# A change to a kernel

A Trainium2 kernel in Tile. Each change is traced through the code before it is run; then its result is given, and at the end why.

## The inputs

From the reference program:

~~~python
D_MODEL = 1024
BATCH = 1
SEQ = 256
DEPTH = 2
N_META = 16
HEAD_DIM = 64
N_Q_HEADS = 8
N_KV_HEADS = 2
GROUP = N_Q_HEADS // N_KV_HEADS
ATTN_WIDTH = N_Q_HEADS * HEAD_DIM
KV_WIDTH = N_KV_HEADS * HEAD_DIM
WINDOW = 128
BLOCK = 128
CONV_CH = D_MODEL // 2
CONV_WIDTH = 31
N_BUCKETS = 32
MAX_DISTANCE = 128
D_FF = 2816
N_EXPERTS = 8
TOP_K = 2
D_EXPERT = 1408
N_DENSE = (DEPTH + 1) // 2
N_MOE = DEPTH // 2
ALPHA = (2 * DEPTH) ** 0.25
BETA = (8 * DEPTH) ** -0.25
LN_EPS = 1e-5
Q_END = ATTN_WIDTH
K_END = Q_END + KV_WIDTH
V_END = K_END + KV_WIDTH
GLU_END = V_END + 2 * CONV_CH
GA_END = GLU_END + D_MODEL
GC_END = GA_END + D_MODEL
IN_WIDTH = GC_END
GRID_W = 64
CTX_LEN = 256
N_MIXERS = 2
N_HEADS = 16
HEAD_DIM_2 = D_MODEL // N_HEADS
NA_KH = 8
NA_KW = 16
NA_QCB = NA_KW
NA_KCB = 2 * NA_KW
WA_KV_HEADS = 4
WA_GROUPS = N_HEADS // WA_KV_HEADS
WA_WINDOW = 128
WA_BLOCK = 128
FFN_RES = 0.5
ROPE_BASE = 10000.0
N_MOD = 9
ALPHA_2 = (2 * DEPTH) ** 0.25
NEG_INF = -1e30
def setup_inputs(seed=0):
    out = dict(first_inputs(seed))
    for name, value in second_inputs(seed + 1).items():
        if name != "x":
            out[name + "_2"] = value
    return out
def setup_inputs(seed=0):
    import zlib
    import numpy as np
    out = dict(_drawn_inputs(seed))
    spreads = {}
    factors = {'conv_b': 4.659,
     'conv_ln_g': 14.112,
     'conv_ln_b': 26.286,
     'sinks': 23.664,
     'ctx_2': 121.39,
     'b_mod_2': 7.934,
     'na_rpb_2': 64.0,
     'wa_sinks_2': 143.894,
     'rel_bias': 2.817,
     'c_ctx_2': 3.21}
    for name, (base, spread) in spreads.items():
        noise = np.random.default_rng([zlib.crc32(name.encode()), seed]).standard_normal(out[name].shape)
        drawn = base * np.exp(spread * noise) if base else spread * noise
        out[name] = __import__('jax').numpy.asarray(drawn.astype(out[name].dtype))
    for name, factor in factors.items():
        out[name] = (out[name] * factor).astype(out[name].dtype)
    return out
~~~

## The kernel

This version passes the check below. Parts that the changes do not touch are left out, as marked.

~~~python
import functools
import itertools
import math
from contextlib import ExitStack, contextmanager, nullcontext
import numpy as np
import concourse.bass as bass
import concourse.tile as tile
from concourse import mybir
from concourse._compat import with_exitstack
from concourse.masks import make_identity
F32 = mybir.dt.float32
F32R = mybir.dt.float32r
# ... lines 13 to 15 left out
OP = mybir.AluOpType
PSUM = bass.MemoryType.PSUM
AX = mybir.AxisListType.X
P = 128
D = 1024
KD = D // P
SEQ = 256
N_META = 16
L = N_META + SEQ
CTX = 256
W2 = SEQ + CTX
LAT, CT = N_META, L
WID = 2 * L
NH1, NKV1 = 8, 2
NH2, NKV2 = 16, 4
HD = 64
WINDOW = 128
CONV_CH = 512
KC = CONV_CH // P
CONV_W = 31
PAD = CONV_W - 1
N_BUCKETS = 32
D_FF = 2816
NE = 8
D_EXP = 1408
GRID_W = 64
# ... lines 42 to 47 stand in the diff
       ("ln_g_2", 6 * D), ("ln_b_2", 6 * D)]
ALPHA = 4 ** 0.25
EPS = 1e-5
FFN_RES = 0.5
NEG = -1e30
NMOD = 9
WB = L + P
TOK1 = [(0, 16), (16, 128), (144, 128)]
# ... lines 56 to 58 left out
def shape_constants():
    c = {}
    d = np.arange(L)
# ... lines 62 to 65 left out
    onehot[bucket, L - 1 - d] = 1.0
# ... lines 67 to 80 left out
    col = np.where((j >= ws) & (j < ws + NA_KW), 0.0, -NEG).astype(np.float32)
    c["mask2"] = np.tile(col, (1, 6))
# ... lines 83 to 89 left out
    n = HD // 4
# ... lines 91 to 93 left out
    for i in range(P):
        dd = i % HD
        pos = (t // GRID_W if dd < HD // 2 else t % GRID_W).astype(np.float32)
        ang = (pos * inv[dd % n]).astype(np.float32)
        cs[i, :SEQ], cs[i, SEQ:] = np.cos(ang), np.sin(ang)
        if dd % (HD // 2) < n:
            rot[i + n, i] = -1.0
        else:
            rot[i - n, i] = 1.0
    c["rope"] = cs
    c["rot"] = rot
    tri = np.ones((P, 2 * P), np.float32)
# ... lines 106 to 111 stand in the diff
    def __init__(self, ctx, tc, a):
        self.tc, self.nc, self.a = tc, tc.nc, a
        self.cp = ctx.enter_context(tc.tile_pool(name="const", bufs=1))
        self.raws = ctx.enter_context(tc.tile_pool(name="raws", bufs=1))
        self.wp = ctx.enter_context(tc.tile_pool(name="weights", bufs=1))
        self.ps = ctx.enter_context(tc.tile_pool(name="psum", bufs=2, space=PSUM))
        self.px = None
# ... lines 119 to 125 stand in the diff
    @contextmanager
    def weights(self, parts):
        with ExitStack() as es:
            if parts > 2:
                wx = es.enter_context(self.pool("wx"))
                self.turns = itertools.cycle([(self.wp, 2), (wx, parts - 2)] + [(self.wp, 2)] * (parts == 3))
            else:
                self.turns = itertools.cycle([(self.wp, 2)])
            yield
    def unit(self, src, kc, ncol):
        nc = self.nc
        raw = self.raws.tile([P, kc, ncol], F32, name="raw", tag="raw", bufs=4)
        nc.sync.dma_start(out=raw, in_=src)
        wp, bufs = next(self.turns)
        w = wp.tile([P, 2, kc, ncol], F32R, name="wt", tag="wt", bufs=bufs)
        nc.scalar.activation(w[:, 0], raw, AF.Copy)
        nc.vector.tensor_sub(w[:, 1], raw, w[:, 0])
        return w[:, 0], w[:, 1]
    def wslice(self, w, k0, kc, c0, n):
        return w[k0 * P:(k0 + kc) * P, c0:c0 + n].rearrange("(k p) n -> p k n", p=P)
    def mm_ps(self):
        return self.pm.tile([P, 512], F32, name="mm", tag="mm", bufs=self.nmm)
    def tr_ps(self):
        return self.ps.tile([P, 512], F32, name="tr", tag="tr", bufs=2)
    def x_ps(self, tag, bufs=1):
        return self.px.tile([P, 512], F32, name=tag, tag=tag, bufs=bufs)
    def back_ps(self):
        return self.x_ps(*next(self.backs)) if self.backs else self.tr_ps()
    def s_ps(self):
        return self.x_ps("sc", self.nsc)
    def pv_ps(self):
        return self.x_ps("pv", self.npv)
    def wm_ps(self):
        return self.x_ps("wm")
    @contextmanager
    def main_banks(self, n):
        self.nmm = n
        with self.pool(f"mm{n}", space=PSUM) as self.pm:
            yield
    @contextmanager
    def banks(self, name):
        with self.pool(name, space=PSUM) as self.px:
            yield
    def mm3(self, out, hi, lo, uh, ul, first, last):
        nc = self.nc
        nc.tensor.matmul(out, hi, uh, start=first, stop=False)
        nc.tensor.matmul(out, hi, ul, start=False, stop=False)
        nc.tensor.matmul(out, lo, uh, start=False, stop=last)
    def prod(self, w, m, u, c0, n, kc, ku=0):
        pt = self.mm_ps()
        hi, lo = w
        for k in range(kc):
# ... lines 178 to 190 stand in the diff
        if scale == 1.0:
            nc.vector.tensor_sub(lo, src, hi)
        else:
            nc.vector.scalar_tensor_tensor(lo, src, scale, hi, op0=OP.mult, op1=OP.subtract)
    def stats(self, src, n, f):
        st = self.ln.tile([P, 2, 6], F32, name="st", tag="st", bufs=4)
        for i in range(f // 512):
            self.nc.vector.bn_stats(out=st[:n, i], in_=src(i))
        return st
    def moments(self, st, n, f):
        nc = self.nc
        mv = self.ln.tile([P, 3], F32, name="mv", tag="mv", bufs=4)
        nc.vector.bn_aggr(out=mv[:n, 0:2], in_=st[:n, :f // 512].rearrange("p a b -> p (a b)"))
        nc.vector.tensor_scalar(mv[:n, 1:2], mv[:n, 1:2], EPS, None, op0=OP.add)
        nc.gpsimd.tensor_tensor(mv[:n, 2:3], mv[:n, 1:2], self.mhalf[:n], op=OP.pow)
        return mv
    def center(self, xt, mv, n, f):
        nc = self.nc
        nc.vector.tensor_scalar(xt[:n, :f], xt[:n, :f], mv[:n, 0:1], mv[:n, 2:3],
                                op0=OP.subtract, op1=OP.mult)
    def to_tokens(self, r, cols, n, kc):
        nc = self.nc
        xt = self.ln.tile([P, kc * P], F32, name="xt", tag="xt", bufs=self.xtb)
        pts = []
        for h in range(kc // 4):
            pt = self.tr_ps()
            for k in range(4):
                nc.tensor.transpose(pt[:n, k * P:(k + 1) * P], r[:, 4 * h + k, cols:cols + n], self.ident)
            nc.scalar.activation(xt[:n, h * 512:(h + 1) * 512], pt[:n], AF.Copy)
            pts.append(pt)
        st = self.stats(lambda i: pts[i][:n], n, kc * P)
        self.center(xt, self.moments(st, n, kc * P), n, kc * P)
        return xt
    def to_features(self, xs, toks, kc, evac, later=None):
        b0 = toks[0][0]
        tot = toks[-1][0] + toks[-1][1] - b0
# ... lines 227 to 239 left out
    def norm(self, r, c0, toks, evac, kc=KD):
        xs = []
        for t0, n in toks:
            xs.append(self.to_tokens(r, c0 + t0, n, kc))
        self.to_features(xs, toks, kc, *(evac if isinstance(evac, tuple) else (evac,)))
        return xs
# ... lines 246 to 248 left out
        def evac(k, pt):
            t = self.ln.tile([P, 272], F32, name="ut", tag="ut", bufs=2)[:, :n]
            nc.scalar.activation(t, pt, AF.Identity, scale=g[:, k:k + 1], bias=b[:, k:k + 1])
            nc.vector.tensor_copy(u[0][:, k, sl], t)
            nc.vector.tensor_sub(u[1][:, k, sl], t, u[0][:, k, sl])
# ... lines 254 to 259 left out
    def consts(self):
        self.ident = self.cp.tile([P, P], F32, name="ident")
# ... lines 262 to 264 left out
    def params(self):
# ... lines 266 to 273 left out
        self.sk1 = cp.tile([P, 2, NH1], F32, name="sk1")
# ... lines 275 to 279 left out
    def scaled_params(self, pool):
        nc, a = self.nc, self.a
        hc = self.cp.tile([P, 2, 2, KC], F32, name="hc")
        self.half = hc
        for i in range(2):
            for j, nm in enumerate(("conv_ln_g", "conv_ln_b")):
                nc.vector.tensor_scalar(hc[:, i, j], self.col(nm, 4 * i, 4), 0.5, None, op0=OP.mult)
        self.dw = pool.tile([P, 2, KC, CONV_W], F32, name="dw")
        dw = self.dw.rearrange("p i k j -> p (i k j)")
        nc.sync.dma_start(out=dw, in_=a["taps"])
        nc.vector.tensor_scalar(dw, dw, 0.5, None, op0=OP.mult)
    def col(self, name, i=0, n=KD, scaled=False):
        c = self.at[name] + i
        return (self.colsA if scaled else self.cols)[:, c:c + n]
    def silu_c(self):
# ... lines 295 to 297 left out
        for t, nm in enumerate(("c_2", "c_ctx_2")):
            th = cp.tile([P, KD], F32, name=f"ct{t}")
            nc.scalar.activation(th, self.col(nm), AF.Tanh, scale=0.5)
            nc.vector.scalar_tensor_tensor(th, th, 1.0, self.col(nm), op0=OP.add, op1=OP.mult)
            nc.vector.tensor_scalar(s[:, :, t], th, 0.5, None, op0=OP.mult)
# ... lines 303 to 307 left out
            nc.vector.memset(self.unit2[:, t, t:t + 1], 1.0)
        self.md = tc.dram_tile([2, 2, NMOD * D], F32, name="md")
    def modulation(self, pool, i, q0, q1):
        nc, a, md, s = self.nc, self.a, self.md, self.csilu
        QW = 1536
# ... lines 313 to 319 stand in the diff
                                     start=k == 0, stop=k == KD - 1, tile_position=(0, 32 * j))
                if k < KD - 1:
                    yield
            ev = pool.tile([P, 384], F32, name="wme", tag="wme", bufs=2)
            nc.scalar.activation(ev, pt[:, :384], AF.Copy)
            for t in range(2):
                nc.gpsimd.dma_start(out=md[i, t, qd * QW:(qd + 1) * QW].rearrange("(j n) -> j n", j=4), in_=ev[t:P:32])
            yield
    def modulation_by_rows(self, i, q0, q1):
        nc, a, md = self.nc, self.a, self.md
        QW = 512
        for qd in range(q0, q1):
            acc = self.ln.tile([P, D], F32, name="macc", tag="xt", bufs=self.xtb).rearrange("p (t n) -> p t n", t=2)
            for k0 in range(0, KD, 4):
                raw = self.raws.tile([P, 4, QW], F32, name="raw", tag="raw", bufs=4)
                nc.sync.dma_start(out=raw, in_=self.wslice(a["w_mod_2"][i], 4 * (k0 // 4), 4, qd * QW, QW))
                for k in range(4):
                    for t in range(2):
                        c = self.csilu[:, k0 + k, t:t + 1]
                        if k0 + k == 0:
                            nc.vector.tensor_scalar(acc[:, t], raw[:, k], c, None, op0=OP.mult)
                        else:
                            nc.vector.scalar_tensor_tensor(acc[:, t], raw[:, k], c, acc[:, t], op0=OP.mult, op1=OP.add)
                if k0 == 0:
                    yield
            pt = self.tr_ps()
            for t in range(2):
                for j in range(4):
                    nc.tensor.matmul(pt[32 * j:32 * j + 32, :P], self.unit2[:, t], acc[:, t, j * P:(j + 1) * P],
                                     start=t == 0, stop=t == 1, tile_position=(0, 32 * j))
            ev = self.ln.tile([P, 272], F32, name="mev", tag="ut", bufs=2)[:, :P]
            nc.scalar.activation(ev, pt[:, :P], AF.Copy)
            for t in range(2):
                nc.gpsimd.dma_start(out=md[i, t, qd * QW:(qd + 1) * QW].rearrange("(j n) -> j n", j=4), in_=ev[t:P:32])
# ... lines 354 to 361 left out
        pt = self.tr_ps()
# ... lines 363 to 368 left out
    def fill(self, n=1):
        for _ in range(n):
            if self.mods is not None and next(self.mods, self) is self:
                self.mods = None
    def mcol(self, i, t, j):
        return self.mod[:, i, t, j * KD:(j + 1) * KD]
    def modulated(self, i, t, js, g, b, nm):
        nc = self.nc
        G = self.cp.tile([P, KD], F32, name=f"G{nm}")
        B = self.cp.tile([P, KD], F32, name=f"B{nm}")
# ... lines 379 to 383 left out
        nc.vector.scalar_tensor_tensor(B, sc, 1.0, b, op0=OP.add, op1=OP.mult)
# ... lines 385 to 389 left out
        for nm, src, shape in (("oh", "onehot", [N_BUCKETS, WB]), ("rb", "rel_bias", [N_BUCKETS, NH1]),
                               ("mask1", "mask1", [P, 432])):
# ... lines 392 to 394 left out
    def bias1_rows(self, bp):
        nc = self.nc
        oh, rb, _ = self.bias_in
        pt = self.tr_ps()
# ... lines 399 to 401 left out
    def bias1(self, B):
# ... lines 403 to 406 left out
        yield
        tiles = ((0, 16, L - 1, 16), (16, 144, L - 1 - 16, P), (160, 272, L - 1 - 144, P))
        for b0, n, x0, rows in tiles:
            nc.gpsimd.dma_start(out=B[:rows, :, b0:b0 + n],
                                in_=bass.AP(tensor=fd.tensor, offset=fd.offset + x0,
                                            ap=[[WB - 1, rows], [P * WB, NH1], [1, n]]))
        for b0, n, x0, rows in tiles:
            m = mask[:rows, b0:b0 + n].unsqueeze(1).to_broadcast([rows, NH1, n])
            nc.gpsimd.tensor_add(B[:rows, :, b0:b0 + n], B[:rows, :, b0:b0 + n], m)
        yield
    def embed(self):
# ... lines 418 to 420 left out
        for i, (t0, n) in enumerate(TOK1):
            xt = self.ln.tile([P, D], F32, name="xt", tag="xt", bufs=self.xtb)
            nc.sync.dma_start(out=xt[:n], in_=a["meta_tokens"] if i == 0 else x[:, i - 1])
            xs.append(xt)
            if i == 0:
                self.params()
        todo = []
        for (t0, n), xt in zip(TOK1, xs):
            mv = self.moments(self.stats(lambda i: xt[:n, i * 512:(i + 1) * 512], n, D), n, D)
            todo.append((xt, mv, n, D))
            if len(todo) > 1:
                self.center(*todo.pop(0))
        nc.vector.tensor_scalar(self.colsA, self.cols, ALPHA, None, op0=OP.mult)
# ... lines 434 to 547 stand in the diff
            nc.scalar.activation(th, pt, AF.Tanh, scale=self.half[:, i, 0, k:k + 1], bias=self.half[:, i, 1, k:k + 1])
            nc.vector.tensor_scalar(y, pt, self.col("conv_ln_g", 4 * i + k, 1), self.col("conv_ln_b", 4 * i + k, 1),
# ... lines 550 to 571 stand in the diff
            hid = []
            for c in range(0, fn, 2):
                m2 = min(2, fn - c)
                ua = self.unit(self.wslice(wa, 0, KD, ca + (f0 + c) * P, m2 * P), KD, m2 * P)
                uv = self.unit(self.wslice(wv, 0, KD, cv + (f0 + c) * P, m2 * P), KD, m2 * P)
                for m in range(m2):
                    pa = self.prod(ua, m, u, c0, n, KD)
                    pv = self.prod(uv, m, u, c0, n, KD)
                    t = pool.tile([P, n], F32, name="sl", tag="sl", bufs=2)
                    nc.scalar.activation(t, pa, AF.Silu)
                    if scale_by is not None:
                        nc.vector.tensor_mul(t, t, scale_by)
                    nc.vector.tensor_mul(t, t, pv)
                    hh = pool.tile([P, 1, n], F32R, name="hh", tag="hh", bufs=hbufs)
# ... lines 586 to 592 stand in the diff
                    pt = self.mm_ps()
                    for k in range(fn):
# ... lines 595 to 601 stand in the diff
            self.nc.vector.tensor_add(r, r, pt)
        return f
    def route(self, pool, rp, h32):
        nc, a = self.nc, self.a
        rt = rp.tile([P, KD, NE], F32, name="rt")
# ... lines 607 to 622 left out
        pt = self.mm_ps()
# ... lines 624 to 627 left out
        pt = self.mm_ps()
        for t in range(2):
            nc.tensor.transpose(pt[:, t * NE:(t + 1) * NE], lt[:, t * P:(t + 1) * P], self.ident[:NE, :NE])
# ... lines 631 to 639 left out
        pt = self.tr_ps()
# ... lines 641 to 698 left out
        args = (pool, pos, wgt, xh, xl)
# ... lines 700 to 703 left out
        cur, late = self.dispatch(*args, runs[0]), None
# ... lines 705 to 735 left out
        c0 = CT if todo[0][0] in (0, 4) else LAT
# ... lines 737 to 763 left out
        u, _, ws = cur
# ... lines 765 to 811 left out
    def ffn2(self, i, j, hA, n, after, cols=None, order=(0, 1)):
# ... lines 813 to 820 left out
        def evac(m, pt, g):
            for t, (c0, cn) in enumerate(gs):
                if g[0] <= c0 < g[0] + g[1]:
                    r = hA[:, m, c0:c0 + cn]
                    nc.vector.scalar_tensor_tensor(r, pt[:, c0 - g[0]:c0 - g[0] + cn], gates[t][:, m:m + 1], r,
                                                   op0=OP.mult, op1=OP.add)
# ... lines 827 to 844 left out
                hid = [[pool.tile([P, n], F32R, name=nm, tag=nm, bufs=8) for nm in ("hh", "hl")] for _ in range(fn)]
# ... lines 846 to 870 left out
    def ln2(self, i, j, hA, nxt):
        g, b = self.col("ln_g_2", (3 * i + j) * KD), self.col("ln_b_2", (3 * i + j) * KD)
        ga, ba = (self.col(nm, (3 * i + j) * KD, scaled=True) for nm in ("ln_g_2", "ln_b_2"))
        def f(t):
            G, B = self.modulated(nxt[0], t, nxt[1], g, b, f"{i}{j}{t}")
# ... lines 876 to 878 left out
    def stack_q(self, dst, src, scale=1.0):
# ... lines 880 to 890 left out
        q, kh, kl, bias, init = it["q"], it["kh"], it["kl"], it["bias"], it["init"]
        nk = kh.shape[-1]
        sp = self.s_ps()
        nc.tensor.matmul(sp[:, :nk], q, kh, start=True, stop=False)
        nc.tensor.matmul(sp[:, :nk], q, kl, start=False, stop=True)
        st = pool.tile([P, 4], F32, name="st4", tag="st4", bufs=6)
        m, rs, es, m1 = (st[:, j:j + 1] for j in range(4))
# ... lines 898 to 916 left out
        nch = it["kh"].shape[-1] // P
        tp = self.tr_ps()
        for c in range(nch):
            nc.tensor.transpose(tp[:, c * P:(c + 1) * P], Pt[:, c * P:(c + 1) * P], self.ident)
        src = tp[:, :nch * P].rearrange("p (c q) -> p c q", c=nch)
# ... lines 922 to 928 left out
        nch = it["kh"].shape[-1] // P
# ... lines 930 to 942 left out
                    PT = pool.tile([P, 4, SEQ], F32, name="PT", tag="PT", bufs=2)
# ... lines 944 to 955 left out
        def evac(m, pt, g):
            for t, (c0, cn) in enumerate(halves(n)):
                if g[0] <= c0 < g[0] + g[1]:
                    r = hA[:, m, c0:c0 + cn]
                    nc.vector.scalar_tensor_tensor(r, pt[:, c0 - g[0]:c0 - g[0] + cn], self.mcol(i, t, 5)[:, m:m + 1], r,
                                                   op0=OP.mult, op1=OP.add)
# ... lines 962 to 972 left out
        src = a["na_rpb_2"][0]
# ... lines 974 to 985 left out
        def fill(j, rest):
            if j < len(gens):
                n = -(-left[j] // rest)
                left[j] -= n
                for _ in itertools.islice(gens[j], n):
                    pass
# ... lines 992 to 994 left out
        for src, kc, ncol in srcs:
# ... lines 996 to 1000 left out
        pt = self.mm_ps()[:, :n]
# ... lines 1002 to 1009 left out
        pt = self.mm_ps()[:, :256]
# ... lines 1011 to 1039 left out
                        def q_evac(pt):
                            with self.ahead(HURRY if cn < W2 and c0 == 0 else 0):
                                for s in range(2):
                                    self.stack_q(hs[2 * m + s][0][:, c0:c0 + cn], pt[s * HD:(s + 1) * HD], -HD ** -0.5)
# ... lines 1044 to 1205 left out
    def final(self, hA, out):
# ... lines 1207 to 1213 left out
        todo = []
        for t0, n in TOK2:
# ... lines 1216 to 1222 left out
        for t0, pts, mv in todo:
            xt = self.ln.tile([P, D], F32, name="xt", tag="xt", bufs=self.xtb)
# ... lines 1225 to 1229 left out
    def run(self, out):
        a = self.a
        self.consts()
        with ExitStack() as es:
            hA = self.block1(es)
# ... lines 1235 to 1237 left out
            with self.ffn_phase(4):
                g, b, ga, ba = self.ln_cols("ln2", 1)
                G, B = self.modulated(0, 0, 0, g, b, "in0")
                self.norm(h2, 0, TOK2, self.affine_out(G, B, ga, ba, self.U, h2, 0, SEQ))
# ... lines 1242 to 1259 left out
    def ffn_phase(self, parts):
        with self.weights(parts), self.main_banks(3), self.banks("pf"), self.pool("ln2", side="right") as self.ln:
            self.lag, self.backs = 4, itertools.repeat(("tb", 3))
            yield
            self.lag, self.backs = 0, None
    def block1(self, es):
        nc, a = self.nc, self.a
        self.act = es.enter_context(self.pool("act", side="right"))
        hA = self.act.tile([P, KD, WID], F32, name="hA")
        u = self.V = [self.act.tile([P, KD, WID], F32R, name=f"u{s}") for s in range(2)]
        with ExitStack() as e1:
            e1.enter_context(self.main_banks(2))
            with ExitStack() as e2:
                e2.enter_context(self.banks("px1"))
                self.backs, self.lag = itertools.cycle([("sc", 2), ("sc", 2), ("pv", 1)]), 1
# ... lines 1275 to 1307 stand in the diff
                h32 = hA[:, :, CT:CT + SEQ]
                def h_evac(k, pt):
                    nc.vector.tensor_scalar(h32[:, k], pt, g[:, k:k + 1], b[:, k:k + 1],
                                            op0=OP.mult, op1=OP.add)
                    nc.scalar.activation(hA[:, k, LAT:CT], pt, AF.Identity, scale=ga[:, k:k + 1],
                                         bias=ba[:, k:k + 1])
                self.xtb = 2
                with self.pool("ln", side="right") as self.ln:
                    xs = self.norm(hA, LAT, TOK2, h_evac)
                    self.backs, self.lag = None, 0
                    self.moe(pool, xs, h32, hA)
        return hA
    def enter_ctx(self, hA):
# ... lines 1321 to 1323 left out
        for t in range(2):
            xt = self.ln.tile([P, D], F32, name="xc", tag="xt", bufs=self.xtb)
            nc.sync.dma_start(out=xt, in_=ctxp[:, t])
            xs.append(xt)
        G, B = self.modulated(0, 1, 0, None, None, "in1")
        ev = self.affine_out(G, B, None, None, self.V, None, CT, CTX)
        def later(k, pt):
            nc.scalar.activation(hA[:, k, CT:CT + CTX], pt, AF.Copy, scale=ALPHA)
        self.to_features(xs, TOK2, KD, ev, later)
    def ln_cols(self, nm, i):
        return [self.col(f"{nm}_{x}", i * KD, scaled=sc) for sc in (False, True) for x in ("g", "b")]
# ... lines 1335 to 1337 left out
_INS = ["x", "meta_tokens", "rel_bias", "w_in",
        "sinks", "w_attn_proj", "w_conv_proj", "w_out", "ln1_g", "ln1_b", "ffn_w_gate", "ffn_w_up", "ffn_w_down",
# ... lines 1340 to 1342 left out
def kernel(**inputs):
# ... lines 1344 to 1346 left out
    arrays, args = {}, {}
    for name in _INS:
        arr = np.ascontiguousarray(inputs[name])
        arrays[f"in_{name}_dram"] = arr
        args[name] = nc.dram_tensor(f"in_{name}_dram", arr.shape, mybir.dt.from_np(arr.dtype),
# ... lines 1352 to 1354 left out
    for name, arr in laid.items():
        arrays[f"in_{name}_dram"] = arr = np.ascontiguousarray(arr)
        args[name] = nc.dram_tensor(f"in_{name}_dram", arr.shape, mybir.dt.from_np(arr.dtype),
                                    kind="ExternalInput").ap()
    for name, arr in shape_constants().items():
        arrays[f"const_{name}_dram"] = arr
        args[name] = nc.dram_tensor(f"const_{name}_dram", arr.shape, mybir.dt.from_np(arr.dtype),
# ... lines 1362 to 1367 left out
~~~

## The check

Each version is built for the chip and then run in the instruction-level simulator with its race detector on. The run must end, and the outputs must be finite and agree with the reference within bounds. A version can fail by a data race, a semaphore race, a deadlock, NaN or inf, wrong values, a read of memory that it has not written, or a refusal by the build. The simulator fills memory that was never written with NaN and refuses most reads of bytes that still belong to an earlier tile. Tile gives a tile its slot at its first write; tiles of one tag take their slots in the order in which the code first writes them, while other ready work may be reordered; a deadlock over slots is found when the kernel is built.

## Change 1, to the kernel above

~~~diff
--- before.py
+++ after.py
@@ -42,6 +42,9 @@
 NA_KH, NA_KW = 8, 16
 NA_ROWS = 7
 HURRY = 600
+ATT1 = [(0, 16, 16, 0), (16, 128, 144, 16), (144, 128, 272, 160)]
+PACE = (1.7, 2.2)
+MIX = {mybir.EngineType.PE, mybir.EngineType.DVE, mybir.EngineType.Activation}
 FIRST = {mybir.EngineType.PE, mybir.EngineType.DVE, mybir.EngineType.Activation, mybir.EngineType.Pool}
 PAR = [("emb_ln_g", D), ("emb_ln_b", D), ("ln1_g", 2 * D), ("ln1_b", 2 * D), ("ln2_g", 2 * D), ("ln2_b", 2 * D),
        ("conv_b", 2 * CONV_CH), ("conv_ln_g", 2 * CONV_CH), ("conv_ln_b", 2 * CONV_CH), ("c_2", D), ("c_ctx_2", D),
@@ -106,6 +109,18 @@
     tri[:, :P] = np.arange(P)[:, None] < np.arange(P)[None, :]
     c["tri"] = tri
     return c
+class Feed:
+    def __init__(self, load, srcs):
+        self.unit, self.srcs, self.ready = load, iter(srcs), []
+    def load(self):
+        src = next(self.srcs, None)
+        if src:
+            self.ready.append(self.unit(*src))
+        return src
+    def get(self):
+        if not self.ready:
+            self.load()
+        return self.ready.pop(0)
 def halves(n):
     return [(0, SEQ), (SEQ, CTX)] if n == W2 else [(0, n)]
 class Net:
@@ -119,7 +134,6 @@
     xtb = 3
     lag = 0
     backs = None
-    nwm = 3
     nsc, npv = 2, 1
     def pool(self, name, **kw):
         return self.tc.tile_pool(name=name, bufs=1, reuse_waits="tile", **kw)
@@ -178,13 +192,6 @@
             self.mm3(pt[:, :n], hi[:, k, m * P:(m + 1) * P], lo[:, k, m * P:(m + 1) * P],
                      u[0][:, ku + k, c0:c0 + n], u[1][:, ku + k, c0:c0 + n], k == 0, k == kc - 1)
         return pt[:, :n]
-    def linear(self, w, col0, ncols, u, c0, n, evac, kc=KD, step=256):
-        for c in range(0, ncols, step):
-            nn = min(step, ncols - c)
-            wt = self.unit(self.wslice(w, 0, kc, col0 + c, nn), kc, nn)
-            for m in range(nn // P):
-                evac(c // P + m, self.prod(wt, m, u, c0, n, kc))
-            self.fill()
     def split(self, src, hi, lo, scale=1.0):
         nc = self.nc
         nc.scalar.activation(hi, src, AF.Copy, scale=scale)
@@ -313,7 +320,7 @@
         for qd in range(q0, q1):
             pt = self.wm_ps()
             for k in range(KD):
-                raw = pool.tile([P, QW], F32, name="wm", tag="wm", bufs=self.nwm)
+                raw = self.raws.tile([P, QW], F32, name="wm", tag="raw", bufs=4)
                 nc.sync.dma_start(out=raw, in_=a["w_mod_2"][i, k * P:(k + 1) * P, qd * QW:(qd + 1) * QW])
                 for j in range(4):
                     nc.tensor.matmul(pt[32 * j:32 * j + 32, :384], s[:, k, :], raw[:, j * 384:(j + 1) * 384],
@@ -434,114 +441,202 @@
         self.center(*todo.pop(0))
         return xs
     def attention1(self, i, pool, q, kT, vtok, B, o):
-        nc = self.nc
-        tiles = [(0, 16, 16, 0), (16, 128, 144, 16), (144, 128, 272, 160)]
-        for q0, n, nk, b0 in tiles[i:]:
-            for g in range(NKV1):
-                S, m, rs = [], pool.tile([P, 4], F32, name="m1", tag="m1", bufs=2), \
-                    pool.tile([P, 8], F32, name="rs1", tag="rs1", bufs=2)
-                for hh in range(4):
-                    h = 4 * g + hh
-                    po = (h % 2) * HD
-                    var = 0 if g * HD == po else 1
-                    sp = self.s_ps()
-                    nc.tensor.matmul(sp[:n, :nk], q[po:po + HD, h // 2, q0:q0 + n], kT[po:po + HD, var, :nk],
-                                     start=True, stop=True)
-                    sb = pool.tile([P, L], F32, name="sb", tag="sb", bufs=6)
-                    nc.vector.tensor_tensor_reduce(out=sb[:n, :nk], in0=sp[:n, :nk], in1=B[:n, h, b0:b0 + nk],
-                                                   scale=1.0, scalar=self.sk1[:n, i, h:h + 1], op0=OP.add,
-                                                   op1=OP.max, accum_out=m[:n, hh:hh + 1])
-                    S.append(sb)
-                sk = self.sk1[:n, i, 4 * g:4 * g + 4]
-                nc.vector.tensor_sub(rs[:n, 4:8], sk, m[:n])
-                nc.vector.tensor_scalar(m[:n], m[:n], -1.0, None, op0=OP.mult)
-                nc.scalar.activation(rs[:n, 4:8], rs[:n, 4:8], AF.Exp)
-                for hh in range(4):
-                    nc.scalar.activation(S[hh][:n, :nk], S[hh][:n, :nk], AF.Exp, bias=m[:n, hh:hh + 1],
-                                         accum_out=rs[:n, hh:hh + 1])
-                nc.vector.tensor_add(rs[:n, 0:4], rs[:n, 0:4], rs[:n, 4:8])
-                nc.vector.reciprocal(rs[:n, 4:8], rs[:n, 0:4])
-                pm = self.tr_ps()
-                nch = (nk - 16) // P
-                pts = []
-                for hh in range(4):
-                    nc.vector.tensor_scalar(S[hh][:n, :nk], S[hh][:n, :nk], rs[:n, 4 + hh:5 + hh], None, op0=OP.mult)
-                    nc.tensor.transpose(pm[:16, hh * P:hh * P + n], S[hh][:n, 0:16], self.ident[:n, :n])
-                PTm = pool.tile([16, 4, P], F32, name="ptm", tag="ptm", bufs=2)
-                nc.vector.tensor_copy(PTm[:, :, :n], pm[:16].rearrange("p (h q) -> p h q", h=4)[:, :, :n])
-                if nch:
-                    for hh in range(4):
-                        pb = self.tr_ps()
-                        for c in range(nch):
-                            nc.tensor.transpose(pb[:, c * P:c * P + n], S[hh][:n, 16 + c * P:16 + (c + 1) * P],
-                                                self.ident[:n, :n])
-                        PTb = pool.tile([P, 2, P], F32, name="ptb", tag="ptb", bufs=4)
-                        nc.scalar.activation(PTb[:, :nch].rearrange("p a b -> p (a b)"), pb[:, :nch * P], AF.Copy)
-                        pts.append(PTb)
-                for hp in range(2):
-                    po_ = self.pv_ps()
-                    for s in range(2):
-                        hh = 2 * hp + s
-                        out = po_[s * HD:(s + 1) * HD, :n]
-                        nc.tensor.matmul(out, vtok[:16, 0, g * HD:(g + 1) * HD], PTm[:, hh, :n],
-                                         start=True, stop=not nch)
-                        for c in range(nch):
-                            nc.tensor.matmul(out, vtok[:, 1 + c, g * HD:(g + 1) * HD], pts[hh][:, c, :n],
-                                             start=False, stop=c == nch - 1)
-                    self.split(po_[:, :n], o[0][:, 2 * g + hp, q0:q0 + n], o[1][:, 2 * g + hp, q0:q0 + n])
-                self.fill()
-    def mixer1(self, i, pool, hA, u, B):
-        nc, a = self.nc, self.a
+        states = [{} for _ in range(len(ATT1[i:]) * NKV1)]
+        keys = [(tl, g) for tl in ATT1[i:] for g in range(NKV1)]
+        args = (i, pool, q, kT, vtok, B, o)
+        stages = (self.scores1, self.turn1, self.values1)
+        for x in range(len(keys) + 2):
+            live = [stages[y](*args, *keys[x - y], states[x - y]) for y in (2, 1, 0) if 0 <= x - y < len(keys)]
+            while live:
+                for gen in list(live):
+                    if next(gen, self) is self:
+                        live.remove(gen)
+                    else:
+                        yield
+    def scores1(self, i, pool, q, kT, vtok, B, o, tl, g, st):
+        nc = self.nc
+        q0, n, nk, b0 = tl
+        S, m, rs = [], pool.tile([P, 4], F32, name="m1", tag="m1", bufs=3), \
+            pool.tile([P, 8], F32, name="rs1", tag="rs1", bufs=3)
+        for hh in range(4):
+            h = 4 * g + hh
+            po = (h % 2) * HD
+            var = 0 if g * HD == po else 1
+            sp = self.s_ps()
+            nc.tensor.matmul(sp[:n, :nk], q[po:po + HD, h // 2, q0:q0 + n], kT[po:po + HD, var, :nk],
+                             start=True, stop=True)
+            sb = pool.tile([P, L], F32, name="sb", tag="sb", bufs=8)
+            nc.vector.tensor_tensor_reduce(out=sb[:n, :nk], in0=sp[:n, :nk], in1=B[:n, h, b0:b0 + nk],
+                                           scale=1.0, scalar=self.sk1[:n, i, h:h + 1], op0=OP.add,
+                                           op1=OP.max, accum_out=m[:n, hh:hh + 1])
+            S.append(sb)
+            self.spend(0.12, 0.1 + nk * 0.00104)
+            if hh % 2:
+                yield
+        sk = self.sk1[:n, i, 4 * g:4 * g + 4]
+        nc.vector.tensor_sub(rs[:n, 4:8], sk, m[:n])
+        nc.vector.tensor_scalar(m[:n], m[:n], -1.0, None, op0=OP.mult)
+        nc.scalar.activation(rs[:n, 4:8], rs[:n, 4:8], AF.Exp)
+        for hh in range(4):
+            nc.scalar.activation(S[hh][:n, :nk], S[hh][:n, :nk], AF.Exp, bias=m[:n, hh:hh + 1],
+                                 accum_out=rs[:n, hh:hh + 1])
+        self.spend(0, 0.15)
+        yield
+        yield
+        nc.vector.tensor_add(rs[:n, 0:4], rs[:n, 0:4], rs[:n, 4:8])
+        nc.vector.reciprocal(rs[:n, 4:8], rs[:n, 0:4])
+        for hh in range(4):
+            nc.scalar.activation(S[hh][:n, :nk], S[hh][:n, :nk], AF.Copy, scale=rs[:n, 4 + hh:5 + hh])
+        self.spend(0, 0.2)
+        st["S"] = S
+    def turn1(self, i, pool, q, kT, vtok, B, o, tl, g, st):
+        nc = self.nc
+        q0, n, nk, b0 = tl
+        S, nch = st["S"], (nk - 16) // P
+        pm = self.tr_ps()
+        for hh in range(4):
+            nc.tensor.transpose(pm[:16, hh * P:hh * P + n], S[hh][:n, 0:16], self.ident[:n, :n])
+        self.spend(0.3, 0)
+        yield
+        PTm = pool.tile([16, 4, P], F32, name="ptm", tag="ptm", bufs=2)
+        nc.vector.tensor_copy(PTm[:, :, :n], pm[:16].rearrange("p (h q) -> p h q", h=4)[:, :, :n])
+        self.spend(0, 0.5)
+        st["PT"] = PTm, []
+        for hh in range(4 if nch else 0):
+            pb = self.tr_ps()
+            for c in range(nch):
+                nc.tensor.transpose(pb[:, c * P:c * P + n], S[hh][:n, 16 + c * P:16 + (c + 1) * P], self.ident[:n, :n])
+            self.spend(0.11 * nch, 0)
+            yield
+            PTb = pool.tile([P, 2, P], F32, name="ptb", tag="ptb", bufs=6)
+            nc.scalar.activation(PTb[:, :nch].rearrange("p a b -> p (a b)"), pb[:, :nch * P], AF.Copy)
+            st["PT"][1].append(PTb)
+    def values1(self, i, pool, q, kT, vtok, B, o, tl, g, st):
+        nc = self.nc
+        q0, n, nk, b0 = tl
+        PTm, pts = st["PT"]
+        nch = (nk - 16) // P
+        for hp in range(2):
+            po = self.pv_ps()
+            for s in range(2):
+                hh = 2 * hp + s
+                out = po[s * HD:(s + 1) * HD, :n]
+                nc.tensor.matmul(out, vtok[:16, 0, g * HD:(g + 1) * HD], PTm[:, hh, :n], start=True, stop=not nch)
+                for c in range(nch):
+                    nc.tensor.matmul(out, vtok[:, 1 + c, g * HD:(g + 1) * HD], pts[hh][:, c, :n],
+                                     start=False, stop=c == nch - 1)
+            self.spend(0.1 + 0.12 * nch, 0)
+            yield
+            self.split(po[:, :n], o[0][:, 2 * g + hp, q0:q0 + n], o[1][:, 2 * g + hp, q0:q0 + n])
+            self.spend(0, 0.2)
+    tp = tv = 0.0
+    def spend(self, pe, dve):
+        self.tp += pe
+        self.tv += dve
+    def mixer1_units(self, i):
+        a = self.a
         w = a["w_in"][i]
+        win = [768, 1280, 512, 0, 256, 1024, 1536] + [1792 + 256 * x for x in range(6)]
+        rest = [1792 + 256 * x for x in (6, 7)]
+        return [(self.wslice(w, 0, KD, c, 256), KD, 256) for c in win] + \
+            [(self.wslice(a["w_attn_proj"][i], 0, KC, c, 512), KC, 512) for c in (0, 512)] + \
+            [(self.wslice(w, 0, KD, c, 256), KD, 256) for c in rest] + \
+            [(self.wslice(a["w_conv_proj"][i], 0, KC, c, 512), KC, 512) for c in (0, 512)] + \
+            [(self.wslice(a["w_out"][i], 0, KD, c, 256), KD, 256) for c in range(0, D, 256)]
+    def mixer1(self, i, pool, hA, u, B, feed):
+        nc = self.nc
         c0, n = (0, L) if i == 0 else (N_META, SEQ)
         toks = TOK1 if i == 0 else [(t - N_META, m) for t, m in TOK1[1:]]
         q, acc = hA[:, 0:4, CT:CT + L], hA[:, 4:8, CT:CT + L]
         kT = pool.tile([P, 2, L], F32, name="kT", tag="kT")
         vT = pool.tile([P, L], F32, name="vT", tag="vT")
         vtok = pool.tile([P, 3, P], F32, name="vtok", tag="vtok")
-        def kv_evac(m, pt):
+        hp = pool.tile([P, KC, PAD + L], F32, name="hp", tag="hp")
+        nc.vector.memset(hp[:, :, 0:PAD], 0.0)
+        o = [self.V[1][:, 4 * s:4 * s + 4, CT:CT + L] for s in range(2)]
+        cT = [self.V[0][:, 4 * s:4 * s + 4, CT:CT + L] for s in range(2)]
+        gt = [pool.tile([P, KD, L], F32, name=f"gt{s}", tag=f"gt{s}") for s in range(2)]
+        mix = self.V
+        sides, taps, due = [], [], []
+        def tap(x):
+            k, j = divmod(x, CONV_W)
+            ac, h = acc[:, k, c0:c0 + n], hp[:, k, c0 + j:c0 + j + n]
+            if j == 0:
+                nc.vector.tensor_scalar(ac, h, self.dw[:, i, k, 0:1], self.col("conv_b", 4 * i + k, 1),
+                                        op0=OP.mult, op1=OP.add)
+            else:
+                nc.vector.scalar_tensor_tensor(ac, h, self.dw[:, i, k, j:j + 1], ac, op0=OP.mult, op1=OP.add)
+            self.spend(0, 0.41)
+            if x == KC * CONV_W - 1:
+                sides.append(["conv", conv_norm(), 2, 0])
+        def drain(key):
+            for sd in [sd for sd in sides if sd[0] == key]:
+                for _ in sd[1]:
+                    pass
+                sides.remove(sd)
+        def val_evac(c, m, pt):
+            nc.scalar.activation(hp[:, 2 * c + m, PAD:], pt, AF.Copy)
+        def gate_evac(c, m, pt):
+            th = pool.tile([P, L], F32, name="th", tag="th", bufs=2)
+            nc.scalar.activation(th, pt, AF.Tanh, scale=0.5)
+            h = hp[:, 2 * c + m, PAD:]
+            nc.vector.scalar_tensor_tensor(h, th, 1.0, h, op0=OP.add, op1=OP.mult)
+            self.spend(0, 0.35)
+            taps.extend(range((2 * c + m) * CONV_W, (2 * c + m + 1) * CONV_W))
+        def v_steps():
+            tp = self.tr_ps()
+            for c, (t0, m_) in enumerate(TOK1):
+                nc.tensor.transpose(tp[:m_, c * P:(c + 1) * P], vT[:, t0:t0 + m_], self.ident)
+            self.spend(0.3, 0)
+            yield
+            nc.scalar.activation(vtok[:16, 0], tp[:16, 0:P], AF.Copy)
+            nc.scalar.activation(vtok[:, 1:3].rearrange("p a b -> p (a b)"), tp[:, P:3 * P], AF.Copy)
+        def kv_evac(c, m, pt):
             if m == 0:
                 nc.scalar.activation(kT[:, 0], pt, AF.Copy)
-                nc.vector.tensor_copy(kT[0:HD, 1], pt[HD:P])
-                nc.vector.tensor_copy(kT[HD:P, 1], pt[0:HD])
+                nc.scalar.activation(kT[0:HD, 1], pt[HD:P], AF.Copy)
+                nc.scalar.activation(kT[HD:P, 1], pt[0:HD], AF.Copy)
             else:
                 nc.scalar.activation(vT, pt, AF.Copy)
-                tp = self.tr_ps()
-                for c, (t0, m_) in enumerate(TOK1):
-                    nc.tensor.transpose(tp[:m_, c * P:(c + 1) * P], vT[:, t0:t0 + m_], self.ident)
-                nc.vector.tensor_copy(vtok[:16, 0], tp[:16, 0:P])
-                nc.vector.tensor_copy(vtok[:, 1:3].rearrange("p a b -> p (a b)"), tp[:, P:3 * P])
-        hp = pool.tile([P, KC, PAD + L], F32, name="hp", tag="hp")
-        nc.vector.memset(hp[:, :, 0:PAD], 0.0)
-        for c in range(2):
-            def val_evac(m, pt):
-                nc.scalar.activation(hp[:, 2 * c + m, PAD:], pt, AF.Copy)
-            def gate_evac(m, pt):
-                th = pool.tile([P, L], F32, name="th", tag="th", bufs=2)
-                nc.scalar.activation(th, pt, AF.Tanh, scale=0.5)
-                h = hp[:, 2 * c + m, PAD:]
-                nc.vector.scalar_tensor_tensor(h, th, 1.0, h, op0=OP.add, op1=OP.mult)
-            self.linear(w, 768 + 256 * c, 256, u, 0, L, val_evac)
-            self.linear(w, 768 + 512 + 256 * c, 256, u, 0, L, gate_evac)
-        self.linear(w, 512, 256, u, 0, L, kv_evac)
-        def q_evac(m, pt):
-            nc.scalar.activation(q[:, m, c0:c0 + n], pt, AF.Copy, scale=HD ** -0.5)
-        self.linear(w, 0, 512, u, c0, n, q_evac)
-        o = [self.V[1][:, 4 * s:4 * s + 4, CT:CT + L] for s in range(2)]
-        self.attention1(i, pool, q, kT, vtok, B, o)
-        gt = [pool.tile([P, KD, L], F32, name=f"gt{s}", tag=f"gt{s}") for s in range(2)]
-        for s in range(2):
-            def g_evac(m, pt):
-                nc.scalar.activation(gt[s][:, m, c0:c0 + n], pt, AF.Tanh, scale=0.5)
-            self.linear(w, 1792 + s * D, D, u, c0, n, g_evac)
-        for k in range(KC):
-            ac = acc[:, k, c0:c0 + n]
-            nc.vector.tensor_scalar(ac, hp[:, k, c0:c0 + n], self.dw[:, i, k, 0:1], self.col("conv_b", 4 * i + k, 1),
-                                    op0=OP.mult, op1=OP.add)
-            for j in range(1, CONV_W):
-                nc.vector.scalar_tensor_tensor(ac, hp[:, k, c0 + j:c0 + j + n], self.dw[:, i, k, j:j + 1], ac,
-                                               op0=OP.mult, op1=OP.add)
-        cT = [self.V[0][:, 4 * s:4 * s + 4, CT:CT + L] for s in range(2)]
+                sides.append(["v", v_steps(), 3, 0])
+        def q_evac(c, m, pt):
+            nc.scalar.activation(q[:, 2 * c + m, c0:c0 + n], pt, AF.Copy, scale=HD ** -0.5)
+            if c == m == 1:
+                drain("v")
+                sides.append(["attention", self.attention1(i, pool, q, kT, vtok, B, o), PACE[i], 0])
+        def g_evac(x, m, pt):
+            nc.scalar.activation(gt[x // 4][:, 2 * (x % 4) + m, c0:c0 + n], pt, AF.Tanh, scale=0.5)
+        def conv_norm():
+            todo = []
+            for t0, m in toks:
+                xt = self.ln.tile([P, KC * P], F32, name="xt", tag="xt", bufs=self.xtb)
+                pt = self.tr_ps()
+                for k in range(KC):
+                    nc.tensor.transpose(pt[:m, k * P:(k + 1) * P], acc[:, k, c0 + t0:c0 + t0 + m], self.ident)
+                self.spend(0.45, 0)
+                yield
+                nc.scalar.activation(xt[:m], pt[:m], AF.Copy)
+                mv = self.moments(self.stats(lambda _: pt[:m], m, KC * P), m, KC * P)
+                todo.append((xt, mv, m, KC * P))
+                self.spend(0, 0.8)
+            for x in todo:
+                yield
+                yield
+                self.center(*x)
+                self.spend(0, 0.55)
+            late = []
+            pt = None
+            tot = toks[-1][0] + toks[-1][1]
+            for k in range(KC + 1):
+                if k < KC:
+                    pt = self.back_ps()
+                    for (t0, m), (xt, *_) in zip(toks, todo):
+                        nc.tensor.transpose(pt[:, t0:t0 + m], xt[:m, k * P:(k + 1) * P], self.ident[:m, :m])
+                    self.spend(0.3, 0)
+                    late.append((k, pt[:, :tot]))
+                    yield
+                if k:
+                    conv_evac(*late.pop(0))
         def conv_evac(k, pt):
             th = pool.tile([P, L], F32, name="th", tag="th", bufs=2)[:, :n]
             y = pool.tile([P, L], F32, name="cy", tag="cy", bufs=2)[:, :n]
@@ -550,22 +645,71 @@
                                     op0=OP.mult, op1=OP.add)
             nc.vector.scalar_tensor_tensor(y, th, 1.0, y, op0=OP.add, op1=OP.mult)
             self.split(y, cT[0][:, k, c0:c0 + n], cT[1][:, k, c0:c0 + n], scale=0.5)
-        self.norm(acc, c0, toks, conv_evac, kc=KC)
-        mix = self.V
-        def pa_evac(m, pt):
-            g = gt[0][:, m, c0:c0 + n]
+            self.spend(0, 1.05)
+        def pa_evac(c, m, pt):
+            g = gt[0][:, 4 * c + m, c0:c0 + n]
             nc.vector.scalar_tensor_tensor(g, g, 1.0, pt, op0=OP.add, op1=OP.mult)
-        def pc_evac(m, pt):
+            self.spend(0, 0.41)
+        def pc_evac(c, m, pt):
+            m += 4 * c
             ga, g = gt[0][:, m, c0:c0 + n], gt[1][:, m, c0:c0 + n]
             nc.vector.scalar_tensor_tensor(g, g, 1.0, pt, op0=OP.add, op1=OP.mult)
             nc.vector.tensor_add(g, g, ga)
             self.split(g, mix[0][:, m, c0:c0 + n], mix[1][:, m, c0:c0 + n], scale=0.5)
-        self.linear(a["w_attn_proj"][i], 0, D, o, c0, n, pa_evac, kc=4, step=512)
-        self.linear(a["w_conv_proj"][i], 0, D, cT, c0, n, pc_evac, kc=4, step=512)
-        def r_evac(m, pt):
-            r = hA[:, m, c0:c0 + n]
+            self.spend(0, 1.05)
+        def r_evac(c, m, pt):
+            r = hA[:, 2 * c + m, c0:c0 + n]
             nc.vector.tensor_add(r, r, pt)
-        self.linear(a["w_out"][i], 0, D, mix, c0, n, r_evac)
+            self.spend(0, 0.35)
+        def all_taps():
+            while taps:
+                tap(taps.pop(0))
+            drain("conv")
+        win, h = (u, 0, L), (u, c0, n)
+        main = [(win, val_evac, 0), (win, gate_evac, 0), (win, kv_evac, 0), (h, q_evac, 0), (h, q_evac, 1),
+                (win, val_evac, 1), (win, gate_evac, 1)] + [(h, g_evac, x) for x in range(6)] + \
+            [((o, c0, n), pa_evac, x) for x in range(2)] + [(h, g_evac, x) for x in (6, 7)] + \
+            [((cT, c0, n), pc_evac, x) for x in range(2)] + [((mix, c0, n), r_evac, x) for x in range(4)]
+        step = 0
+        for (src, t0, tn), evac, c in main:
+            wt = feed.get()
+            if evac is pa_evac:
+                drain("attention")
+            if evac is pc_evac:
+                all_taps()
+            if evac is r_evac and c == 0:
+                while due:
+                    _, ev, *x = due.pop(0)
+                    ev(*x)
+            kc = wt[0].shape[1]
+            for m in range(wt[0].shape[2] // P):
+                pt = self.mm_ps()[:, :tn]
+                for k in range(kc):
+                    self.mm3(pt, wt[0][:, k, m * P:(m + 1) * P], wt[1][:, k, m * P:(m + 1) * P],
+                             src[0][:, k, t0:t0 + tn], src[1][:, k, t0:t0 + tn], k == 0, k == kc - 1)
+                    self.spend(3 * (0.0 + tn * 0.000417), 0)
+                    step += 1
+                    while due and due[0][0] <= step:
+                        _, ev, *x = due.pop(0)
+                        ev(*x)
+                    if m == 0 and k == 2:
+                        if feed.load():
+                            self.spend(0, 2.2)
+                    for sd in list(sides):
+                        sd[3] += 1
+                        while sd[3] >= sd[2]:
+                            sd[3] -= sd[2]
+                            if next(sd[1], self) is self:
+                                sides.remove(sd)
+                                break
+                    while taps and self.tv + 0.2 < self.tp:
+                        tap(taps.pop(0))
+                due.append((step + 2, evac, c, m, pt))
+            if i == 0:
+                self.fill()
+        while due:
+            _, ev, *x = due.pop(0)
+            ev(*x)
     def swiglu(self, pool, wa, ca, wv, cv, wd, u, c0, n, out_evac, parts=PARTS, scale_by=None, hbufs=10):
         nc = self.nc
         for pi, (f0, fn) in enumerate(parts):
@@ -586,7 +730,6 @@
                     hl = pool.tile([P, 1, n], F32R, name="hl", tag="hl", bufs=hbufs)
                     self.split(t, hh[:, 0], hl[:, 0])
                     hid.append((hh, hl))
-                self.fill(1 + (c == 2))
             for c in range(0, D, 256):
                 wt = self.unit(self.wslice(wd, f0, fn, c, 256), fn, 256)
                 for m in range(2):
@@ -595,7 +738,6 @@
                         self.mm3(pt[:, :n], wt[0][:, k, m * P:(m + 1) * P], wt[1][:, k, m * P:(m + 1) * P],
                                  hid[k][0][:, 0], hid[k][1][:, 0], k == 0, k == fn - 1)
                     out_evac(pi, c // P + m, pt[:, :n])
-                self.fill()
     def add_evac(self, hA, c0, n):
         def f(pi, m, pt):
             r = hA[:, m, c0:c0 + n]
@@ -1275,33 +1417,37 @@
                 bpool = e2.enter_context(self.pool("bias", side="right"))
                 B = bpool.tile([P, NH1, 432], F32, name="bias1")
                 with self.weights(2), self.pool("bprep", side="right") as bp:
+                    feed = Feed(self.unit, self.mixer1_units(0))
                     with self.pool("ln") as self.ln:
                         with self.tc.manual_schedule(engines=FIRST):
                             self.bias1_in(bp)
                             xs = self.embed()
                             self.bias1_rows(bp)
+                            feed.load()
                             self.to_features(xs, TOK1, KD, *self.affine_out(*self.ln_cols("emb_ln", 0), u, hA, 0, L))
                             self.scaled_params(bpool)
                             self.silu_c()
                     self.mods = self.bias1(B)
-                    with self.pool("mix1") as pool, self.pool("lnc") as self.ln:
-                        self.mixer1(0, pool, hA, u, B)
+                    with self.pool("mix1") as pool, self.pool("lnc") as self.ln, self.tc.manual_schedule(engines=MIX):
+                        self.mixer1(0, pool, hA, u, B, feed)
                 mp = e2.enter_context(self.pool("modw", side="right"))
                 self.mods = self.modulation(mp, 0, 0, 2)
                 with self.weights(3):
                     with self.pool("ln") as self.ln:
                         self.norm(hA, 0, TOK1, self.affine_out(*self.ln_cols("ln1", 0), u, hA, 0, L))
-                    self.fill(4)
+                        self.fill(5)
                     with self.pool("ffn1") as pool:
                         self.swiglu(pool, a["ffn_w_gate"][0], 0, a["ffn_w_up"][0], 0, a["ffn_w_down"][0],
                                     u, 0, L, self.add_evac(hA, 0, L))
                 with self.weights(2):
+                    feed = Feed(self.unit, self.mixer1_units(1))
+                    feed.load()
                     with self.pool("ln") as self.ln:
                         self.norm(hA, 0, TOK1, self.affine_out(*self.ln_cols("ln2", 0), u, hA, 0, L))
-                    self.fill(4)
-                    with self.pool("mix1") as pool, self.pool("lnc") as self.ln:
-                        self.mixer1(1, pool, hA, u, B)
-                self.fill(96)
+                        self.fill(5)
+                    with self.pool("mix1") as pool, self.pool("lnc") as self.ln, self.tc.manual_schedule(engines=MIX):
+                        self.mixer1(1, pool, hA, u, B, feed)
+                self.fill(6)
             self.backs = itertools.cycle([("pg", 1), ("pu", 1), ("ga", 2), ("ga", 2)])
             g, b, ga, ba = self.ln_cols("ln1", 1)
             with self.weights(3), self.pool("moe") as pool, self.banks("pm"):
~~~

### Trace

1. Hunks in order.
 - Constants `ATT1`, `PACE`, `MIX` are added.
 - `Feed` prefetches weight units.
 - `nwm` and `linear` go.
 - `modulation` takes its row tile from `raws`, tag `raw`, bufs 4.
 - `attention1` becomes a generator over `scores1`, `turn1`, `values1` (tags `sb` 8, `m1`/`rs1` 3, `ptm` 2, `ptb` 6; banks `sc`, `tr`, `pv`).
 - `mixer1` becomes one loop with deferred evacuations (`due`), side generators and convolution taps.
 - `swiglu` loses its fills.
 - `block1` opens feeds, uses `manual_schedule(engines=MIX)`, and has new fill counts 5, 5, 6.

2. Does `Feed` hand out units in the order `main` uses them? `win` holds columns 768, 1280, 512, 0, 256, 1024, 1536, then 1792 + 256x for x = 0..5: 13 units. `main` runs val0, gate0, kv, q0, q1, val1, gate1, then g 0..5: 13 also. Val1 should be 768 + 256 = 1024 and gate1 1280 + 256 = 1536; both match. Then attn_proj 2, g 6 and 7, conv_proj 2, w_out 4: 23 on each side. `w[:, 0]` has shape [P, kc, ncol], so `wt[0].shape[1]` is 8 or 4 and `shape[2] // P` is 2 or 4.

3. Weight slots. The `wt` tag has two slots of 2·8·256·4 = 16384 bytes (2·4·512·4 is the same). At trip 0 the unit preloaded by `feed.load()` is popped, and at m = 0, k = 2 the next is loaded into the other slot. At trip 1 the load takes trip 0's slot, whose matmuls were all emitted earlier. The last trip loads nothing, since `next(self.srcs, None)` gives None. No ordered engine waits on something later.

4. Main accumulator banks: `main_banks(2)`, each evacuated late. After output m ends, `due.append((step + 2, ...))`; the pop is at the second k step of output m+1, before output m+2 asks for a bank. With kc = 4 that still falls inside m+1. The trailing output of one unit is popped in the next, and the last by the final `while due`. Every release precedes the reuse in program order, which matters because PE, DVE and Activation are kept in order.

5. Could a matmul be traced before the evacuation that feeds it?
 - Attention: `q_evac` with c = m = 1 runs `drain("v")` and only then creates the attention side, so `q`, `kT` and `vtok` are written.
 - pa reads `o`: `drain("attention")` precedes its matmuls.
 - pc reads `cT`: `all_taps()` finishes taps and convolution norm.
 - w_out reads `mix`: the `r_evac and c == 0` branch flushes `due`, so `pc_evac` for output 7 is traced.
 - `pc_evac` writes `mix` over `u` columns 0:L; the last reader of `u`, g 7, was emitted before.
 - `pc_evac` reads `gt[1]` slices 6 and 7. Their second `g_evac` is popped two steps into pc's first output, before any `pc_evac`.

6. Attention pipeline slots. For x = 1, `turn1` of group 0 holds four `sb` tiles while `scores1` of group 1 writes four: eight, the pool's count. At x = 2, `scores1` reuses group 0's, and `while live` has exhausted group 0's `turn1`. `ptb`: `values1` holds four while `turn1` may write four more, but only six slots exist. Is that a lock? Round 1: `values1` emits the hp = 0 matmuls and `turn1` the `pm` transposes. Round 2: the split, then the hp = 1 matmuls, and `turn1` emits `PTm` and the first `pb`. Round 3 writes the first new `PTb`, round 5 the third, which needs a freed slot. All reads of the old four were emitted by round 2, so the wait is satisfiable. `pv` has one bank, and each `split` precedes the next `pv_ps()`.

7. The sharper question: `conv_norm` uses `tr` and `back_ps()`, which cycles sc, sc, pv. If it ran beside attention, a held `pv` could block PE ahead of a matmul whose evacuation sits before the release on Activation: a cycle. Can they overlap? The conv side starts only at tap 123. Taps run while `self.tv + 0.2 < self.tp`. In layer 0, 13 units of 16 steps at 3·272·0.000417 = 0.34 give about 71; attention's PE share adds about 10. On the other side, 13 loads of 2.2 give 28.6, gates 1.4, attention about 13.5. The surplus is about 37, or 90 taps at 0.41, short of 124 when pa drains attention. Layer 1 works with 256 columns and a carry near one unit, again about 90. So conv starts after attention ends.

8. Conv alone: two back tiles are held, k−1 and k; at k = 2 tile 0 has been evacuated. Any three consecutive entries of sc, sc, pv hold distinct slots, and the fourth returns to the first's tag after its release. `tr` is held once, and `xt` needs three for three token tiles, with `xtb = 3`. The widths match: `tot` = 272 or 256, which is `n`.

9. Bias `B`: `bias1` is advanced by `self.fill()` after each layer-0 unit. It has two printed yields besides its left-out head, and attention starts in unit 5. The Pool adds are traced by then.

10. Modulation. Each `qd` piece yields 7 times in the k loop and once after its DMA: 8, two pieces 16. The fills give 5 + 5 + 6 = 16, so the second piece's output DMA is traced. Its `wm` bank lies alone (sc 2, pv 1, wm 1, mm 2, tr 2 = 8), so an open group across the FFN is not disturbed; the Trainium skill's PSUM page ties `first_mm` clearing to the bank and quadrants written. The row tile is 6144 bytes against the `raw` unit's 8192, so the shared slot holds it. The spent generator is left in `self.mods`; code after it is left out.

11. Operands. `activation(S, S, AF.Copy, scale=rs[...])` takes a [P,1] pointer; the ScalarE page allows scale as a per-partition operand. The `kT` half swaps moved to Activation, 64 partitions starting at 64 and 0, reading PSUM and writing fp32 SBUF. `turn1` reads only what it transposed: `pm[:16]` up to n, `pb` up to nch·P with n = 128.

12. Space: `sb` grows by 2176 bytes and `ptb` by 2048, `m1`/`rs1` by a few dozen or padding, while `modw` loses three 6144-byte tiles. Layer 0 does not have that saving. The constant pool is partly left out, so its total cannot be formed.

13. Weighing: no printed line yields wrong order, an unwritten read or a certain slot cycle. The riskiest new access is the PE writes of `conv_norm` into shared `pv`/`sc` banks under fixed engine order; the tap budget together with `drain("attention")` before pa closes it. Remaining doubt lies in space and in left-out users of the removed helpers. The forecast is a pass.

Verdict before the run: it passes the check (chance of passing: 77 in 100).

### Result

The version passed the check.

## Why change 1 passed

A near version read memory that it had not written, or went out of bounds:

~~~text
RuntimeError: Attempt to read data for sbuf tensor u0_78 (id: 9) accessed memory that's uninitialized
~~~

From that version to this one:

~~~diff
--- before.py
+++ after.py
@@ -568,4 +568,6 @@
                 nc.vector.scalar_tensor_tensor(ac, h, self.dw[:, i, k, j:j + 1], ac, op0=OP.mult, op1=OP.add)
             self.spend(0, 0.41)
+            if x == KC * CONV_W - 1:
+                sides.append(["conv", conv_norm(), 2, 0])
         def drain(key):
             for sd in [sd for sd in sides if sd[0] == key]:
@@ -669,5 +671,4 @@
             [((o, c0, n), pa_evac, x) for x in range(2)] + [(h, g_evac, x) for x in (6, 7)] + \
             [((cT, c0, n), pc_evac, x) for x in range(2)] + [((mix, c0, n), r_evac, x) for x in range(4)]
-        ntap = 0
         step = 0
         for (src, t0, tn), evac, c in main:
@@ -704,7 +705,4 @@
                     while taps and self.tv + 0.2 < self.tp:
                         tap(taps.pop(0))
-                        ntap += 1
-                        if ntap == KC * CONV_W:
-                            sides.append(["conv", conv_norm(), 2, 0])
                 due.append((step + 2, evac, c, m, pt))
             if i == 0:
~~~

The place most easily broken is the start of the convolution norm. Taps run from two sites: the paced `while taps and self.tv + 0.2 < self.tp:` and `all_taps()`, whose loop calls `tap(taps.pop(0))` and then `drain("conv")`. In the passing version the side is appended inside `tap` itself, at `if x == KC * CONV_W - 1:`, that is x = 123, so whichever site runs the last tap creates it. `drain("conv")` then runs whatever is left of that generator, and every `conv_evac` writes `cT` before the pc matmuls read it.

In the near version only the paced loop counted `ntap` up to 124. Taps run by `all_taps()` were not counted, so if any were left at pc the count never reached 124, no "conv" side existed, and `drain("conv")` did nothing. `cT[0]` is `self.V[0][:, 4 * s:4 * s + 4, CT:CT + L]` for s = 0, the tensor named `u0`. The message names a read of uninitialized memory in `u0_78`, which fits: pc's matmuls read columns CT onward that nothing had written. That the failing read is pc's first matmul is likely; the message names only the tensor. The deciding rule is the code's order of creation and drain, together with the simulator's check on unwritten bytes.

On a chip. No chip run of this version is shown, and a pass in the simulator leaves that open.

The trace in hindsight. The forecast was right, but step 5 passed the deciding place too lightly: "`all_taps()` finishes taps and convolution norm" holds only because `tap` appends the side at x = 123, a line it did not quote. Step 7 counts the paced taps only up to pa; what makes that append matter is taps still left at pc, which the trace did not count. Its figures are estimates and were not run.

Step 8 stands when recounted: only two back tiles are held at a time, and the fourth returns to the first's tag after the first was evacuated. In step 7, "Layer 1 works with 256 columns" is inexact, since the five units that `main` runs with `win` use 272 columns there too; the count stays about 90. No step's conclusion is false.

Step 12 rested on a total that could not be formed, and step 9 on a left-out head of `bias1`; the pass settles both, the second for the simulator only.

To carry over. When work can be finished by a paced loop or by a forced flush, check that whatever it triggers at its last item is started on both paths before the consumer drains it.
